# A change to a kernel

A Trainium2 kernel in Tile. Each change is traced through the code before it is run; then its result is given, and at the end why.

## The inputs

From the reference program:

~~~python
D_MODEL = 1024
BATCH = 1
SEQ = 256
DEPTH = 2
GRID_W = 64
CTX_LEN = 256
F32 = jnp.float32
EPS = 1e-6
NEG_INF = -1e30
HEAD_DIM = 64
ROPE_THETA = 10000.0
RET_HEADS = 4
RET_DK = 64
RET_DV = 128
RET_CHUNK = 128
WIN_HEADS = 8
WIN_KV_HEADS = 2
WINDOW = 128
WIN_BLOCK = 128
NA_HEADS = 8
NA_KH = 8
NA_KW = 16
NA_QCOLS = 16
NA_BAND = NA_QCOLS + NA_KW
GDN_HEADS = 4
GDN_DK = 128
GDN_DV = 128
GDN_CHUNK = 64
SHORT_CONV = 3
N_BRANCH = 4
BRANCH_W = 512
N_EXPERTS = 32
N_GROUPS = 8
EXPERTS_PER_GROUP = N_EXPERTS // N_GROUPS
TOP_K = 2
D_EXPERT = 512
MOE_BLOCK = 128
IN_NAMES = tuple(n for n, _ in IN_LAYOUT)
IN_OFFSETS = tuple(sum(w for _, w in IN_LAYOUT[:i + 1]) for i in range(len(IN_LAYOUT) - 1))
D_IN = sum(w for _, w in IN_LAYOUT)
GDN_QKV = 2 * GDN_HEADS * GDN_DK + GDN_HEADS * GDN_DV
kernel_name = 'hybrid_prefix_dit_retention_window_natten_gdn_moe'
~~~

The reference program's inputs, by name, type and shape:

~~~text
x: float32 [1, 256, 1024]
c: float32 [1, 1024]
ctx: float32 [1, 256, 1024]
c_ctx: float32 [1024]
w_mod: float32 [2, 1024, 6144]
b_mod: float32 [2, 6144]
norm1: float32 [2, 1024]
norm2: float32 [2, 1024]
w_in: float32 [2, 1024, 5904]
ret_decay: float32 [2, 2, 4]
ret_gn: float32 [2, 512]
win_qnorm: float32 [2, 64]
win_knorm: float32 [2, 64]
win_sink: float32 [2, 8]
na_qnorm: float32 [2, 64]
na_knorm: float32 [2, 64]
na_rpb: float32 [2, 8, 15, 31]
gdn_conv: float32 [2, 3, 1536]
gdn_a_log: float32 [2, 2, 4]
gdn_dt_bias: float32 [2, 2, 4]
gdn_norm: float32 [2, 128]
w_branch: float32 [2, 4, 512, 1024]
w_merge: float32 [2, 1024, 4096]
w_out: float32 [2, 1024, 1024]
w_router: float32 [1024, 32]
router_bias: float32 [32]
w_e_gate: float32 [2, 32, 1024, 512]
w_e_up: float32 [2, 32, 1024, 512]
w_e_down: float32 [2, 32, 512, 1024]
~~~

## The kernel

This version passes the check below. Parts that the changes do not touch are left out, as marked.

~~~python
import itertools
from collections import deque
from contextlib import ExitStack, contextmanager
import numpy as np
import concourse.bass as bass
from concourse import mybir
from concourse.bass import ds
F32 = mybir.dt.float32
F32R = mybir.dt.float32r
I32 = mybir.dt.int32
AF = mybir.ActivationFunctionType
OP = mybir.AluOpType
# ... lines 13 to 15 left out
D = 1024
# ... lines 17 to 21 left out
FKB, RKB, WLO = 152, 56, 32
FSEG = (16, 16, 16, 16, 8, 80)
RSEG = (16, 16, 8, 8, 8)
KB = lambda a, b: (a * 256, b * 256)
ZDENSE, ZIN, ZPRJ, ZRAW = KB(16, FKB), KB(16, 48), KB(103, FKB), KB(0, 16)
# ... lines 27 to 31 left out
ZW = (KB(16, 104), KB(16, 122))
ZMIX = (KB(104, FKB), KB(122, FKB))
ZYK = (KB(95, 103), KB(122, FKB))
# ... lines 35 to 46 left out
def shaped(v, shape):
    if len(shape) == 3:
        v = v.rearrange("p (a b) -> p a b", a=shape[1])
    elif len(shape) == 4:
        v = v.rearrange("p (a b c) -> p a b c", a=shape[1], b=shape[2])
    elif len(shape) == 5:
        v = v.rearrange("p (a b c d) -> p a b c d", a=shape[1], b=shape[2], c=shape[3])
    return v
class Arena:
    UNIT = 64
    def __init__(self, pool, segs, dt, name):
# ... lines 58 to 62 left out
        for i, (n, e) in enumerate(zip(segs, ends)):
            self.seg.append([int(e - n) // self.UNIT, int(e) // self.UNIT, None])
# ... lines 65 to 73 left out
    def alloc(self, shape, lo=0, hi=None, first=False):
        n = int(np.prod(shape[1:]))
        u = -(-n // self.UNIT)
        zone = ((lo, hi),) if isinstance(lo, int) else lo
        best = None
        for o in itertools.chain(*(range(a // self.UNIT, (self.n if b is None else b // self.UNIT) - u + 1)
                                   for a, b in zone)):
            if not any(a <= o and o + u <= b for a, b, _ in self.seg):
                continue
            m = 0
            for f in self.freed[o:o + u]:
                if f is None:
                    m = None
                    break
                m = max(m, f)
            if m is not None and (best is None or m < best[0]):
                best = (m, o)
                if m == 0 or first:
                    break
        assert best is not None, ("arena full", shape, sum(f is None for f in self.freed) * self.UNIT * 4 // 1024,
                                  len(self.live))
        o = best[1]
        for i in range(o, o + u):
            self.freed[i] = None
        a, t = next((a, t) for a, b, t in self.seg if a <= o < b)
        v = shaped(t[:, (o - a) * self.UNIT:(o - a) * self.UNIT + n], shape)
        self.live[id(v)] = (v, o, u, shape)
        return v
    def since(self, lo, n):
        return max(self.freed[lo // self.UNIT:(lo + n) // self.UNIT])
    def free(self, *views):
        for v in views:
            _, o, u, _ = self.live.pop(id(v))
            self.clock += 1
            for i in range(o, o + u):
                self.freed[i] = self.clock
class Net:
    def __init__(self, tc, ctx, a, dbg):
# ... lines 112 to 118 left out
        self.F = Arena(self.big, [k * 256 for k in FSEG], F32, "arenaF")
# ... lines 120 to 124 left out
        self.zone = ZDENSE
        self.pre = {}
        self.filler = iter(())
# ... lines 128 to 155 left out
    def consts(self):
# ... lines 157 to 190 left out
        self.xd = self.dram.tile([512, D], F32, name="xd")
# ... lines 192 to 206 left out
    def wsplit(self, src, eng=None):
# ... lines 208 to 211 left out
        for j in range(0, kk, h):
# ... lines 213 to 217 left out
            self.F.free(r)
# ... lines 219 to 221 left out
    def win_chunk(self, l, col, n, eng=None):
        if (l, col) not in self.pre:
            self.pre[l, col] = self.wsplit(self.a['w_in'][l].rearrange("(p k) n -> p k n", k=8)[:, :, col:col + n], eng)
        return self.pre.pop((l, col))
    def ahead(self, l, col, n, eng=None):
        self.pre[l, col] = self.win_chunk(l, col, n, eng)
    def mm3(self, ps, L, R, first, last):
        mm = self.nc.tensor.matmul
        mm(ps, L[0], R[0], start=first, stop=False)
        mm(ps, L[0], R[1], start=False, stop=False)
        return mm(ps, L[1], R[0], start=False, stop=last)
    def chunk(self, make, groups, reg):
        for n, (f, after) in enumerate(groups):
            ps = make()
            for k in range(8):
                m = self.mm3(ps, *f(k), k == 0, k == 7)
            with self.tc.issue_after(m.ins):
                after(ps)
            done = n == len(groups) - 1
            if done:
                self.R.free(*reg)
            yield done
    def run(self, work):
        for _ in work:
            pass
    def feed(self, n=1, whole=False):
        swap = lambda: (self.sects, self.tails)
        mine = swap()
        self.sects, self.tails = self.other
        while n > 0 or (whole and self.mid):
            done = next(self.rest, None)
            if done is None:
                break
            self.mid = not done
# ... lines 256 to 262 stand in the diff
        c0 = 2048 * r
        for j in range(4):
            b = a['b_mod'][l:l + 1, c0 + 512 * j:c0 + 512 * j + 512]
            nc.sync.dma_start(sb[32 * j:32 * j + 32], bass.AP(tensor=b.tensor, offset=b.offset, ap=[[0, 32], [1, 512]]))
# ... lines 267 to 278 stand in the diff
        if keep:
            self.mod0 = sb
        else:
            nc.sync.dma_start(self.modd[l][r], sb)
            self.F.free(sb)
        yield
    def fill(self):
        next(self.filler, None)
    def cols(self, l):
        nc = self.nc
        self.pcol = self.sm("pcol", (128, 48), 1)
        nc.sync.dma_start(self.pcol, self.a['pcol'][l])
        self.conv = self.sm("conv", (128, 12, 3), 1)
        self.tsc(self.conv.rearrange("p a b -> p (a b)"), self.pcol[:, 0:36], 0.5)
        mc = self.sm("mc", (128, 2, 2, 8), 1)
        if l:
            v = self.modd[l][0].rearrange("(w h z) (p k) -> h p w z k", w=2, h=2, k=8)
            for h in range(2):
                for s in range(2):
                    nc.sync.dma_start(mc[64 * h:64 * h + 64, s], v[h, :, :, s])
        else:
            ps = self.pst("pmc", 32).rearrange("p (k w s) -> p k w s", k=8, w=2)
            sb = self.mod0.rearrange("q (p k) -> q k p", k=8)
            for k in range(8):
                for h in range(2):
                    sel = self.ident.rearrange("p (w c) -> p w c", w=2)[:, :, 32 * h:32 * h + 2]
                    nc.tensor.matmul(ps[64 * h:64 * h + 64, k], sb[:, k], sel, start=True, stop=True)
            nc.vector.tensor_copy(mc, ps.rearrange("p k w s -> p s w k"))
            self.F.free(self.mod0)
        A = self.sm("A1", (128, 2, 8), 1)
        for s in range(2):
            self.stt(A[:, s], mc[:, 1 - s, 1], 1.0, self.pcol[:, 40:48], OP.add, OP.mult)
        self.mod1 = (A, mc)
    def rnorm(self, out, x):
        ss = self.sm("ss", (128, 2))
        self.nc.scalar.activation(out, x, AF.Square, accum_out=ss[:, 0:1])
        self.rsq(ss[:, 1:2], ss[:, 0:1], 1.0 / D, 1)
        self.tsc(out, x, ss[:, 1:2])
    def norm_x(self, x):
        nc = self.nc
        xT = self.big_(8, 512)
        for t in range(4):
            xx = x(t)
            sq = self.big_(D)
            self.rnorm(sq, xx)
            self.F.free(xx)
# ... lines 325 to 334 left out
            self.F.free(sq)
# ... lines 336 to 338 left out
    def hidden(self, l, xT):
# ... lines 340 to 355 left out
        self.F.free(xT)
    def norm_h(self, l, x, more):
# ... lines 358 to 361 left out
        with self.use(5):
            for t in range(4):
# ... lines 364 to 369 left out
                self.rsq(ss[:, 3:4], ss[:, 2:3], 1.0 / D, 1)
# ... lines 371 to 398 left out
    def step(self, new=None, first=False):
# ... lines 400 to 402 left out
        if started or (not first and hasattr(new, "__next__") and next(new, 0) is None):
            self.tails.append(new)
# ... lines 405 to 407 left out
    def projT(self, l, col, n, c0, sink, halves=False):
        w, reg = self.win_chunk(l, col, n)
        cs = [slice(m * 128, m * 128 + 128) for m in range(n // 128)]
        if halves:
            pp = [self.pdt() for _ in cs]
            for c, m in itertools.product((0, 256), range(len(pp))):
# ... lines 414 to 418 left out
            self.R.free(*reg)
            return
        self.run(self.chunk(lambda: self.pdt()[:, :512 - c0],
# ... lines 422 to 432 left out
    def use(self, bufs, *zone, first=False):
        self.sects.append((bufs, {}, zone or self.zone, first))
        yield
        for _, regions in self.sects.pop()[1].values():
            self.F.free(*regions)
    def rot(self, tag, n, bufs):
        _, rings, zone, first = self.sects[-1]
        if tag not in rings:
            rings[tag] = [0, [self.F.alloc((128, n), *zone, first=first) for _ in range(bufs)]]
# ... lines 442 to 444 left out
    def s2(self, name, shape=(128, 512)):
        return shaped(self.rot("s2", 512, self.sects[-1][0])[:, :int(np.prod(shape[1:]))], shape)
    def sm(self, name, shape, bufs=2):
# ... lines 448 to 450 left out
        return shaped(self.rot(name, n, bufs), shape)
    def big_(self, *shape):
        return self.F.alloc((128,) + shape, *self.zone)
# ... lines 454 to 471 left out
    def params(self, l):
# ... lines 473 to 490 left out
        wq, wk = prow[:, 32:96], prow[:, 96:160]
        self.tsc(wq, wq, 0.125)
# ... lines 493 to 496 left out
        for j, g in enumerate((wq, wk)):
# ... lines 498 to 519 left out
    def gdn_ab(self, l, tiles):
# ... lines 521 to 527 left out
        for n, (k, h) in enumerate(itertools.product(range(2), self.hT)):
# ... lines 529 to 599 left out
    def gdn(self, l, tiles):
# ... lines 601 to 607 left out
        def systems(hp, zone):
            with self.use(4, *zone):
                AT[hp], A[hp] = self.gdn_at(l, hp, tiles, P[hp][0])
            Y[hp] = self.gdn_inv(l, hp, AT[hp], zone)
        def solve(hp):
            self.feed(FD[l][hp], True)
            XX = self.gdn_xx(l, hp, *Y[hp])
            with self.use(4, *ZCH):
                self.gdn_lev(l, AT[hp], XX)
            self.F.free(AT[hp])
            self.nc.sync.dma_start(XX[:, 0][:, :, c2], A[hp][:, :, c2])
            return XX
        def scan(hp, XX):
            kq, kn, vn, rq, sg = P[hp]
            self.drain()
            o = self.F.alloc((128, 4, 2, 128), *ZCH, first=True)
            with self.use(4, *ZCH, first=True):
                self.gdn_scan(l, hp, tiles, kq, kn, vn, XX[:, 0], XX[:, 1], o)
            self.F.free(XX, kq, kn, vn)
            with self.use(4, *ZCH):
                self.gdn_fin(l, hp, tiles, o, rq, sg)
        proj(0)
        systems(0, ZCH)
        proj(1)
        XX = solve(0)
        systems(1, ZC2)
        scan(0, XX)
        scan(1, solve(1))
    def gdn_proj(self, l, hp, tiles):
        nc = self.nc
        c0 = 128 * tiles[0]
        zin = KB(16 + 16 * hp, 32 + 16 * hp)
        kq = self.F.alloc((128, 2, 4, 2, 128), *zin, first=True)
        kn = self.F.alloc((128, 4, 2, 128), *zin, first=True)
        vn = self.F.alloc((128, 4, 2, 128), *zin, first=True)
        rk = self.sm("rk", [128, 2, 4])
        rq = self.sm("rq", [128, 2, 4])
        ssk = self.sm("ssk", [128, 2, 4])
        ssq = self.sm("ssq", [128, 2, 4])
# ... lines 647 to 652 stand in the diff
            jk = self.sm("jk", (128, 128), 2)
            for c in range(4):
                nc.scalar.activation(jk, pt[:, c], AF.Square, accum_out=ssk[:, m, c:c + 1])
            self.rsq(rk[:, m], ssk[:, m], 1.0, 4)
            self.tt(kn[:, :, m], pt, rk[:, m][:, :, None].to_broadcast([128, 4, 128]), OP.mult)
            yield
            p2 = self.pkt("pkt2").rearrange("p (c n) -> p c n", c=4)
            for c in range(4):
                nc.tensor.transpose(p2[:, c], kn[:, c, m], self.ident)
            nc.scalar.activation(kq[:, m, :, 0], p2, AF.Copy)
# ... lines 663 to 674 stand in the diff
            for i, c in enumerate(tiles):
                nc.tensor.transpose(pt[:, i], q[:, i], self.ident)
                nc.scalar.activation(jk, pt[:, i], AF.Square, accum_out=ssq[:, m, c:c + 1])
            t0 = tiles[0]
            self.rsq(rq[:, m, t0:], ssq[:, m, t0:], 1.0, len(tiles))
            self.tsc(rq[:, m, t0:], rq[:, m, t0:], 128 ** -0.5)
        self.projT(l, OFF['gdn_k'] + 256 * hp, 256, 0, ksink, l == 1 and hp == 0)
        self.projT(l, OFF['gdn_v'] + 256 * hp, 256, 0, vsink)
        self.projT(l, OFF['gdn_q'] + 256 * hp, 256, c0, qsink)
        sg = self.dram.tile([128, 4, 256], F32, name=f"sg{l}{hp}")
        def gs(t, ps):
            g = self.s2("gsp", (128, 256))
            self.gate_sink(g, ps)
            nc.sync.dma_start(sg[:, t], g)
        self.run(self.projN(l, OFF['gdn_g'] + 256 * hp, 256, tiles, gs))
        self.drain()
        return kq, kn, vn, rq, sg
    def gdn_at(self, l, hp, tiles, kq):
        nc, G = self.nc, self.G
        AT = self.F.alloc((128, 2, 8, 128), *ZAT)
        aqd = self.dram.tile([128, 2, 8, 128], F32, name=f"aqd{l}{hp}")
        for c in range(4):
            pa = self.pst("pkk").rearrange("p (m n) -> p m n", m=2)
            for m in range(2):
                rhs = kq[:, m, c].rearrange("p a b -> p (a b)") if c in tiles else kq[:, m, c, 0]
                nc.tensor.matmul(pa[:, m, :rhs.shape[-1]], kq[:, m, c, 0], rhs, start=True, stop=True)
            pb = self.pst("pgb").rearrange("p (d m n) -> p d m n", d=2, m=2)
            dt = self.s2("dt", (128, 2, 2, 128))
            for d in range(2):
                for m in range(2):
                    s = 4 * c + 2 * hp + m
                    nc.tensor.transpose(pb[:, d, m], G['gc'][:, d, s:s + 1].to_broadcast([128, 128]), self.ident)
                    self.stt(dt[:, d, m], pb[:, d, m], G['gc'][:, d, s:s + 1],
                             self.m_slo if d == 0 else self.m_sup, OP.subtract, OP.add)
# ... lines 709 to 722 left out
    def gdn_inv(self, l, hp, AT, zone):
# ... lines 724 to 729 left out
        S, L = (self.F.alloc((128, 32, 32), *zone) for _ in range(2))
        Y, t = (self.F.alloc((128, 32, 16), *zone) for _ in range(2))
# ... lines 732 to 744 left out
        self.F.free(S, L)
        return Y, t
    def gdn_xx(self, l, hp, Y, t):
# ... lines 748 to 757 left out
        self.F.free(Y, t)
# ... lines 759 to 849 left out
                nc.tensor.matmul(pa[:, i], AQ[:, d, 2 * c + m], v1[:, i], start=True, stop=True)
                if step:
                    nc.tensor.matmul(pq[:, i], kq[:, m, c, 1], S[:, i], start=True, stop=True)
                oo = o[:, c, m]
                if (c, m) in seen:
                    self.tt(oo, oo, pa[:, i], OP.add)
                else:
                    nc.scalar.activation(oo, pa[:, i], AF.Copy)
                    seen.add((c, m))
                if step:
                    self.stt(oo, pq[:, i], G['eg'][:, d, s:s + 1], oo, OP.mult, OP.add)
            if step < 3:
                S = sn
    def gdn_fin(self, l, hp, tiles, o, rq, sg):
        nc = self.nc
        t0, nt = tiles[0], len(tiles)
        ss = self.sm("oss", [128, 3, 4, 2])
        for c in tiles:
            for m in range(2):
                jk = self.sm("jk", (128, 128), 2)
                nc.scalar.activation(jk, o[:, c, m], AF.Square, accum_out=ss[:, 0, c, m:m + 1])
        q, f, u = ss[:, 0, t0:], ss[:, 1, t0:], ss[:, 2, t0:]
        rv = rq[:, :, t0:].rearrange("p m c -> p c m")
        self.tt(u, rv, rv, OP.mult)
        self.tt(u, u, q, OP.mult)
        self.rsq(f.rearrange("p c m -> p (c m)"), u.rearrange("p c m -> p (c m)"), 1.0 / 128, 2 * nt)
        self.tt(f, f, rv, OP.mult)
        for c in tiles:
            for m in range(2):
                self.stt(o[:, c, m], o[:, c, m], ss[:, 1, c, m:m + 1], self.gnorm, OP.mult, OP.mult)
            of = o[:, c].rearrange("p m n -> p (m n)")
            g = self.s2("gld", (128, 256))
            nc.sync.dma_start(g, sg[:, c])
            self.tt(of, of, g, OP.mult, nc.gpsimd)
# ... lines 884 to 889 stand in the diff
                self.nc.tensor.transpose(pt[:, i], o[:, c, m], self.ident)
            self.yout(3, 2 * hp + m, 0, pt[:, :len(tiles)].rearrange("p c n -> p (c n)"), yo[:, m])
            yield
        self.F.free(o, yo)
    def ret_proj(self, l, tiles):
        nc = self.nc
        qkT = self.F.alloc((128, 2, 2, 512), *ZIN)
        v = self.F.alloc((128, 4, 512), *ZIN)
        sg = self.dram.tile([128, 4, 512], F32, name=f"rsg{l}")
        def qk_sink(j):
            def sink(t, ps):
                z = self.sm("zt", (128, 4, 64), 4)
                pv = ps.rearrange("p (h d) -> p h d", h=4)
                if t >= 2:
                    zz = self.s2("rzz", (128, 4, 64))
                    nc.scalar.activation(zz, pv, AF.Copy)
# ... lines 906 to 911 stand in the diff
                for m in range(2):
                    nc.tensor.transpose(pt[:, m], zf[:, m * 128:(m + 1) * 128], self.ident)
                dst = qkT[:, j, :, t * 128:(t + 1) * 128]
                if j == 0:
                    self.tsc(dst, pt, 0.125)
                else:
                    nc.vector.tensor_copy(dst, pt)
            return sink
        yield from self.projN(l, OFF['ret_q'], 256, tiles, qk_sink(0))
        yield from self.projN(l, OFF['ret_k'], 256, range(4), qk_sink(1))
        for h in range(2):
            yield from self.projN(l, OFF['ret_v'] + 256 * h, 256, range(4),
                                  lambda t, ps: nc.scalar.activation(v[:, t, 256 * h:256 * h + 256], ps, AF.Copy))
        for h in range(2):
            cs = slice(256 * h, 256 * h + 256)
            def gs(t, ps):
                g = self.s2("rgsp", (128, 256))
                self.gate_sink(g, ps)
                self.tt(g, g, self.rgn[:, cs], OP.mult, nc.gpsimd)
                nc.sync.dma_start(sg[:, t, cs], g)
            yield from self.projN(l, OFF['ret_g'] + 256 * h, 256, tiles, gs)
        self.drain()
        self.qkv = qkT, v, sg
    def ret_attn(self, l, tiles):
        nc = self.nc
        rx = self.sm("rx", (128, 3, 384), 1)
        x, pos, mneg = rx[:, 0], rx[:, 1], rx[:, 2]
        nc.gpsimd.iota(x, pattern=[[1, 384]], base=-128, channel_multiplier=-1, allow_small_or_imprecise_dtypes=True)
        self.tsc(pos, x, 0.0, op0=OP.max)
        self.tsc(mneg, x, -1.0, 0.0, OP.mult, OP.max)
        for h in range(4):
            self.step(self.ret_head(h, tiles, rx), True)
            self.feed(FT[tiles[0] // 2])
        self.drain()
        self.F.free(*self.qkv[:2])
    def ret_head(self, h, tiles, rx):
# ... lines 948 to 959 left out
        self.tt(T[:, 1], T[:, 1], e2, OP.add, nc.gpsimd)
        b = slice(64 * (h % 2), 64 * (h % 2) + 64)
        pair = h // 2
        sgl = self.s2("rsgl", (128, 4, 128))
        nc.sync.dma_start(sgl[:, tiles[0]:], sg[:, tiles[0]:, 128 * h:128 * h + 128])
        def scores(dst, jt, q0, tab):
            pq = self.pst("prs", 256)
            nc.tensor.matmul(pq, qkT[b, 1, pair, 128 * jt:128 * jt + 128], qkT[b, 0, pair, q0:q0 + 256],
                             start=True, stop=True)
            self.tt(dst[:, jt], pq, tab[:, 128 - 128 * (jt % 2):384 - 128 * (jt % 2)], OP.mult)
        sc = self.sm("rsc", (128, 4, 256), 2)
        for jt in range(4):
            scores(sc, jt, 256, T[:, 1 if jt < 2 else 0])
        if tiles[0] == 0:
            scc = self.s2("rscc", (128, 2, 256))
            for jt in range(2):
                scores(scc, jt, 0, T[:, 0])
        yield
        yn = self.sm("ryn", (128, 4, 128), 2)
        st = self.sm("rst", [128, 4, 6])
        mv = self.sm("rmv", [128, 4, 2])
        rs = self.sm("rrs", [128, 4])
        po = self.pst("pro").rearrange("p (t n) -> p t n", t=4)
        for t in tiles:
            lat = t >= 2
            js = range(4) if lat else range(2)
            src = sc if lat else scc
            for j in js:
                nc.tensor.matmul(po[:, t], src[:, j, 128 * (t % 2):128 * (t % 2) + 128],
                                 v[:, j, 128 * h:128 * h + 128], start=(j == 0), stop=(j == js[-1]))
            nc.vector.bn_stats(st[:, t], po[:, t])
            nc.vector.bn_aggr(mv[:, t], st[:, t])
        self.rsq(rs[:, tiles[0]:], mv[:, tiles[0]:, 1], 1.0, len(tiles))
# ... lines 993 to 998 stand in the diff
            nc.tensor.transpose(pt[:, i], yn[:, t], self.ident)
        self.yout(0, h, 0, pt[:, :len(tiles)].rearrange("p t n -> p (t n)"))
    def head_norm(self, ps, H, out_raw):
        nc = self.nc
        pv = self.s2("hraw", (128, H, 64))
        nc.scalar.activation(pv, ps.rearrange("p (h d) -> p h d", h=H), AF.Copy)
        sq = self.s2("hsq", (128, H, 64))
        nc.scalar.activation(sq, pv, AF.Square)
        ss = self.sm("hss", [128, 2, 4], 4)
        nc.vector.tensor_reduce(out=ss[:, 0, :H], in_=sq, axis=AX.X, op=OP.add)
        self.rsq(ss[:, 1, :H], ss[:, 0, :H], 1.0 / 64, H)
        self.tt(out_raw, pv, ss[:, 1, :H][:, :, None].to_broadcast([128, H, 64]), OP.mult)
    def stacked(self, t, pt, A=None, K=None, gain=None):
        nc = self.nc
        h = slice(0, 64), slice(64, 128)
        for e in range(2):
            own, oth = h[e], h[1 - e]
            p = pt[own]
            hi, lo = (A[own, e, :, t], A[oth, e, :, t]) if K is None else (K[0][own, e, :, t], K[1][own, :, t])
            if gain is None:
                nc.scalar.activation(hi, p, AF.Copy)
                self.tt(lo, p, asf(hi), OP.subtract)
            else:
                nc.scalar.activation(hi, p, AF.Copy, scale=gain[own])
                self.stt(lo, p, gain[own], asf(hi), OP.mult, OP.subtract)
            if K is not None:
                nc.gpsimd.tensor_copy(K[0][oth, e, :, t], asf(hi))
    def win_proj(self, l, tiles):
        nc = self.nc
        c0 = 128 * tiles[0]
        kh, kl = (self.F.alloc((128, 2, 1, 512), *ZWK) for _ in range(2))
        v = self.F.alloc((128, 4, 128), *self.zone, first=True)
        def ksink(t, ps):
# ... lines 1032 to 1041 left out
            yield
            yield
# ... lines 1044 to 1054 left out
        def qsink(A, name):
            def sink(t, ps):
# ... lines 1057 to 1063 left out
                yield
                yield
# ... lines 1066 to 1073 left out
        yield from self.projN(l, OFF['win_k'], 256, range(4), ksink)
        for g in range(2):
            A = self.F.alloc((128, 2, 2, 512 - c0), *ZWA[l][g])
            yield from self.projN(l, OFF['win_q'] + 256 * g, 256, tiles, qsink(A, f'win{g}'))
    def na_proj(self, l, tiles, half):
# ... lines 1079 to 1082 left out
        def sink(A, K, gc):
            def f(t, ps):
                z = self.sm("zt", (128, 4, 64), 4)
                self.head_norm(ps, 4, z)
                yield
                yield
# ... lines 1089 to 1095 left out
        yield from self.projN(l, OFF['na_q'] + 256 * half, 256, tiles, sink(A, None, 2))
        K = kh, kl = self.F.alloc((128, 2, 2, 512), *zk, first=True), self.F.alloc((128, 2, 512), *zl, first=True)
        yield from self.projN(l, OFF['na_k'] + 256 * half, 256, range(4), sink(None, K, 3))
        v = self.F.alloc((128, 4, 256), *self.zone, first=True)
# ... lines 1100 to 1103 left out
        yield from self.projN(l, OFF['na_v'] + 256 * half, 256, range(4), vsink)
# ... lines 1105 to 1117 left out
    def pair(self, l, win, half, st, c, c0, A, kh, kl, v):
# ... lines 1119 to 1128 left out
        for i, it in enumerate(its):
# ... lines 1130 to 1136 left out
            for e, ps in enumerate(pss):
# ... lines 1138 to 1157 left out
                P.append(p)
            yield
        PT = [self.sm(f"PT{e}", (128, 4, 2, 128), 1)[:, :nj] for e in range(2)]
        for i in range(2):
# ... lines 1162 to 1166 left out
            yield
        py = self.pst("py", 256)
# ... lines 1169 to 1174 left out
        if c and st:
            self.F.free(*((A, kh, kl, v) if half or not win else (A,)))
    def gates(self, l, tiles, i, qs):
# ... lines 1178 to 1181 left out
        for q in qs:
            wg, reg = self.wsplit(wm[:, :, i * D + q * 256:i * D + (q + 1) * 256])
# ... lines 1184 to 1188 left out
            yield from self.chunk(lambda: self.pdt("pgate")[:, :nt],
# ... lines 1190 to 1192 left out
    def ysplit(self, i, nt):
# ... lines 1194 to 1196 left out
        else:
            yr = self.big_(4, nt)
# ... lines 1199 to 1203 left out
        self.F.free(yr)
        return yh, yl
    def merge(self, l, tiles):
        nc, a = self.nc, self.a
        nt = 128 * len(tiles)
        acc = self.big_(8, nt)
        for n, i in enumerate((0, 1, 3, 2)):
            yh, yl = self.ysplit(i, nt)
            for q in range(4):
# ... lines 1213 to 1227 left out
                self.R.free(*reg)
            self.R.free(yh, yl)
        out = []
        for c in range(0, nt, 256):
# ... lines 1232 to 1235 left out
            out.append((hi, lo))
        self.F.free(acc)
        return out
    def prep2(self, l):
        nc, a = self.nc, self.a
        self.a2d = self.dram.tile([2, D], F32, name=f"a2d{l}")
# ... lines 1242 to 1246 left out
        for t, r, w in ((sc, 2, 0), (sh, 1, 1)):
            v = self.modd[l][r].rearrange("(w h z) (p k) -> w h p z k", w=2, h=2, k=8)
            for h in range(2):
                nc.sync.dma_start(t[64 * h:64 * h + 64], v[w, h, :, 0:2])
        for s in range(2):
            self.stt(sc[:, s], sc[:, s], 1.0, n2, OP.add, OP.mult)
        nc.sync.dma_start(self.a2d.rearrange("s (p k) -> p s k", k=8), sc)
        ps = self.pst("pbw")
        for k in range(8):
            nc.tensor.matmul(ps[:32, 0:2], wr[:, k], sh[:, :, k], start=(k == 0), stop=(k == 7))
        bw = self.sm("bwc", (128, 2), 1)
        nc.vector.tensor_copy(bw[:32], ps[:32, 0:2])
        pb = self.pst("pbw2")
        for s in range(2):
            nc.tensor.transpose(pb[:, 32 * s:32 * s + 32], bw[:32, s:s + 1].to_broadcast([32, 128]), self.ident[:32, :32])
        self.bw = self.sm("bw", (128, 2, 32), 1)
        nc.vector.tensor_copy(self.bw, pb[:, :64].rearrange("p (s n) -> p s n", s=2))
        self.wr = self.sm("wr", (128, 8, 32), 1)
        nc.sync.dma_start(self.wr, a['w_router'].rearrange("(k p) n -> p k n", p=128))
    def out_half(self, l, s, acc, x, rows, i0, last):
        nc, a = self.nc, self.a
        grow, A = rows
        wo = a['w_out'][l].rearrange("(k p) n -> p k n", p=128)
        xa = self.F.alloc((128, 2, D), *ZTR[l])
        ss = self.sm("ss2", (128, 2, 6))
        pl = [self.pst("plog", 32) for _ in range(2)]
        def sink(i, q, ps):
            cs = slice(q * 256, q * 256 + 256)
            tm = self.sm("otm", (128, 256), 3)
            xx = x[:, i0 + i, cs]
            self.stt(tm, ps, 0.5, grow[:, cs], OP.mult, OP.mult)
            eng = nc.vector if q == 3 and last else nc.gpsimd
            self.tt(xx, xx, tm, OP.add, eng)
# ... lines 1280 to 1285 stand in the diff
            hT = self.sm("hT2", (128, 2, 128), 3)
            nc.scalar.activation(hT, pt[:, :2], AF.Copy)
            yield
            for k in range(2):
                nc.tensor.matmul(pl[i], hT[:, k], self.wr[:, 2 * q + k], start=(q == 0 and k == 0),
                                 stop=(q == 3 and k == 1))
        for q in range(4):
            w, reg = self.wsplit(wo[:, :, q * 256:(q + 1) * 256])
            self.run(self.chunk(lambda: self.pdt("pout")[:, :256],
                                [(lambda k, i=i: ([v[:, k, 128 * i:128 * i + 128] for v in acc], w[k]),
                                  lambda ps, i=i: self.step(sink(i, q, ps))) for i in range(2)], reg))
        self.drain()
        self.F.free(grow, A)
        self.R.free(*acc)
        nc.vector.tensor_reduce(out=ss[:, :, 4], in_=ss[:, :, 0:4], axis=AX.X, op=OP.add)
        self.tsc(ss[:, :, 4], ss[:, :, 4], 1.0 / D, EPS, OP.mult, OP.add)
        self.tt(ss[:, :, 5], ss[:, :, 4], self.mhalf[:, :2], OP.pow, nc.gpsimd)
        return xa, ss, pl
    def row(self, l, stream, ch, zone=None):
        t = self.F.alloc((128, D), *(zone or self.zone))
        s = self.modd[l][ch // 2, 64 * (ch % 2) + 1 - stream:64 * (ch % 2) + 2 - stream]
        src = bass.AP(tensor=s.tensor, offset=s.offset, ap=[[0, 128], [32 * 512, 2], [1, 512]])
        self.nc.sync.dma_start(t.rearrange("p (j n) -> p j n", j=2), src)
        return t
    def dense(self, l):
        tiles = [0, 1, 2, 3] if l == 0 else [2, 3]
        nt = 128 * len(tiles)
        self.c0 = 128 * tiles[0]
        self.yd = [self.dram.tile([128, 4, nt], F32, name=f"y{i}{l}") for i in range(4)]
        self.thd = [self.dram.tile([128, 8, nt], F32, name=f"th{i}{l}") for i in range(4)]
        dense = self.use(5, *ZPRJ, first=True)
        dense.__enter__()
        self.aside = l == 0
        gates = [self.gates(l, tiles, i, range(4)) for i in range(3)]
        self.rest = itertools.chain(gates[0], gates[1], self.ret_proj(l, tiles))
        self.other = list(self.sects), []
        self.gdn(l, tiles)
        self.feed(FD[l][2])
# ... lines 1324 to 1330 stand in the diff
        self.rest = gates[2]
        with self.use(6, *ZRET):
            self.ret_attn(l, tiles)
        self.F.renew(3, F32R)
        self.feed(1 << 20)
        self.zone = ZATT
        self.yk = self.F.alloc((128, 4, nt), *ZYK[l])
        self.done = {}
        last = [self.gates(l, tiles, 3, (q,)) for q in range(4)]
        na = [self.na_proj(l, tiles, half) for half in range(2)]
        self.rest = itertools.chain(self.win_proj(l, tiles), *((na[0], na[1], *last) if l else
                                    (itertools.islice(na[0], 4), last[0], na[0], last[1], na[1], *last[2:])))
        with self.use(6, first=True):
            for name, n in zip(('win0', 'win1', 'na0', 'na1'), FG[l]):
                while name not in self.done:
                    self.feed()
                self.attn(l, tiles, name, n)
            self.drain()
        for i in FR:
            self.F.renew(i, F32)
        self.feed(1 << 20)
        for _ in self.filler:
            pass
        self.tap(f'na{l}', self.yk)
        for i, n in ((0, 'ret'), (1, 'win'), (3, 'gdn')):
            self.tap(f'{n}{l}', self.yd[i])
        self.R.free(*self.hT)
        dense.__exit__(None, None, None)
        self.aside = False
# ... lines 1360 to 1366 stand in the diff
        T = lambda shape, name: c.tile(shape, F32, name=name)
        self.iota = T([128, 256], "c_iota")
        nc.gpsimd.iota(self.iota, pattern=[[1, 256]], base=0, channel_multiplier=0, allow_small_or_imprecise_dtypes=True)
        self.slot = T([128, 16], "c_slot")
        nc.gpsimd.iota(self.slot, pattern=[[128, 16]], base=0, channel_multiplier=1, allow_small_or_imprecise_dtypes=True)
        self.desc = T([128, 32], "c_desc")
        nc.gpsimd.iota(self.desc, pattern=[[-1, 32]], base=32, channel_multiplier=0, allow_small_or_imprecise_dtypes=True)
        self.e64 = T([128, 32], "c_e64")
        nc.gpsimd.iota(self.e64, pattern=[[64, 32]], base=0, channel_multiplier=0, allow_small_or_imprecise_dtypes=True)
        self.g256 = T([128, 8], "c_g256")
        nc.gpsimd.iota(self.g256, pattern=[[256, 8]], base=0, channel_multiplier=0, allow_small_or_imprecise_dtypes=True)
        self.rb = T([128, 32], "c_rb")
    def route(self, l, tiles, acc, x, xload):
        nc = self.nc
        T = len(tiles)
        R = dict(hh=[], hl=[], pos=[self.sm(f"pos{k}", (128, T), 1) for k in range(2)],
                 w=[self.sm(f"wk{k}", (128, T), 1) for k in range(2)], oh=[], rk=[], P=None)
        self.prep2(l)
        rows = {}
        for n, i0 in enumerate(range(0, T, 2)):
            s = tiles[i0] // 2
            for i in (i0, i0 + 1):
                nc.sync.dma_start(x[:, i], xload(tiles[i]))
            A = self.F.alloc((128, D), *ZTR[l])
            v = self.a2d[1 - s:2 - s]
            rows[n] = self.row(l, s, 2, ZTR[l]), A
            nc.sync.dma_start(A, bass.AP(tensor=v.tensor, offset=v.offset, ap=[[0, 128], [1, D]]))
        for n, i0 in enumerate(range(0, T, 2)):
            s = tiles[i0] // 2
            B = self.row(l, s, 3)
            last = n == T // 2 - 1
            xa, ss, pl = self.out_half(l, s, acc[n], x, rows[n], i0, last)
            if last:
                R['first'] = self.gather0(R, T)
            chain, w = self.route_half(n, i0, s, ss, pl, R)
            if last:
# ... lines 1403 to 1405 left out
            hh, hl = (self.R.alloc((128, 2, D), 0, ZH[l][0] or WLO * 256) for _ in range(2))
            for i in range(2):
                h = xa[:, i]
                if last:
                    with self.tc.issue_after(chain):
# ... lines 1411 to 1415 left out
            R['hh'].append(hh)
            R['hl'].append(hl)
            for ks in ((slice(0, 4), slice(4, 8)) if last else (slice(0, 8),)):
                for i in range(2):
# ... lines 1420 to 1422 left out
                    self.tt(lp, hv, asf(hp), OP.subtract, nc.vector if last else nc.gpsimd)
            self.F.free(xa, B)
        R['late'] = w
        return R
    def route_half(self, n, i0, s, ss, pl, R):
# ... lines 1428 to 1463 left out
        M = S("M", 2, T, 32)
        chain = nc.vector.tensor_tensor(out=M[:, 0], in0=oh[0], in1=oh[1], op=OP.add).ins
# ... lines 1466 to 1488 left out
        R['oh'].append(oh)
        R['rk'].append(rk)
# ... lines 1491 to 1500 left out
        return chain, weights
# ... lines 1502 to 1544 left out
    def tok_rows(self, cols, T, zone, dst=None):
        nc = self.nc
        out = []
        for j, c in enumerate(cols):
# ... lines 1549 to 1551 left out
            r = dst[j] if dst else self.F.alloc((128, 128 * T), *zone)
            nc.scalar.activation(r, ps[:, :128 * T], AF.Copy)
            out.append(r)
# ... lines 1555 to 1559 left out
    def gather0(self, R, T):
# ... lines 1561 to 1565 left out
        def prod(kk, j, ts):
            hv = [[v.rearrange("q a (k p) -> q a k p", k=8) for v in R[k]] for k in ('hh', 'hl')]
            for t, h in itertools.product(ts, range(2)):
# ... lines 1569 to 1573 left out
        def part(*kks):
# ... lines 1575 to 1581 left out
            if kk == 3:
                self.R.free(OH)
# ... lines 1584 to 1588 left out
    def gather(self, R, T, pos, n):
# ... lines 1590 to 1605 left out
        self.R.free(OH)
        return XT
    def wslots(self, l):
# ... lines 1609 to 1611 left out
        self.wq = deque()
        slots = [(self.F, o) for o in range(ZW[l][0], ZW[l][1] - n + 1, n)]
        slots.sort(key=lambda v: self.F.since(v[1], n))
        for i in (3, 4):
            self.R.renew(i, F32)
        if l:
            self.R.renew(1, F32)
            slots += [(self.R, o) for o in range(ZH[l][0], ZH[l][1], n)]
        self.wreg = [(ar, ar.alloc(sh, o, o + n)) for ar, o in slots]
        once = []
        for ar, lo, hi in [(self.R, o * 256 - n, o * 256) for o in (RKB - 8, RKB)] + [(self.F, *ZRAW)]:
            v = ar.alloc(sh, lo, hi)
            self.once[id(v)] = ar
            once.append(v)
        reg = [v for _, v in self.wreg]
        late = 3 if l else 0
        self.wq += reg[:len(reg) - late] + once + reg[len(reg) - late:]
    def expert(self, l, name, e, k, half):
# ... lines 1630 to 1632 left out
        v = self.wq.popleft()
        t = shaped(v, (128, k // 2, 4096 // k))
        self.nc.sync.dma_start(t, src)
        return t, v
    def wfree(self, W):
        for _, v in W:
            if id(v) in self.once:
                ar = self.once.pop(id(v))
                ar.free(v)
# ... lines 1642 to 1644 left out
            else:
                self.wq.append(v)
# ... lines 1647 to 1652 left out
    def mlp(self, l, XT, es, rows, slotcol, parts, more=None):
# ... lines 1654 to 1669 left out
        yield
# ... lines 1671 to 1673 left out
        yield
# ... lines 1675 to 1681 left out
        yield
# ... lines 1683 to 1688 left out
        yield
        py = [self.pst("py") for _ in range(2)]
        for half in range(2):
            W = [self.expert(l, 'w_e_down', e, 4, half) for e, _ in es]
            for h in range(2):
                cs = slice(512 * h, 512 * h + 512)
                for k in range(2):
                    for j in range(len(es)):
                        self.pe(py[h][64 * j:64 * j + 64], aT[:, 2 * half + k, 64 * j:64 * j + 64],
                                W[j][0][:, k, cs], half == 0 and k == 0, half == 1 and k == 1)
            self.wfree(W)
        yh, yl = (self.R.alloc((128, D)) for _ in range(2))
        for h in range(2):
            cs = slice(512 * h, 512 * h + 512)
            nc.scalar.activation(yh[ps_, cs], py[h][ps_], AF.Copy)
            self.tt(yl[ps_, cs], py[h][ps_], asf(yh[ps_, cs]), OP.subtract)
        parts.append((OT, yh, yl))
    def combine(self, tiles, x, parts, g2, np_=128, last=False):
        nc = self.nc
        for i, t in enumerate(tiles):
            for h in range(2):
                cs = slice(512 * h, 512 * h + 512)
                ps = self.pkt("pcomb")
                q = [(OT, y) for OT, yh, yl in parts for y in (yh, yl)]
                for j, (OT, y) in enumerate(q):
                    self.pe(ps, OT[:np_, 128 * i:128 * i + 128], y[:np_, cs], j == 0, j == len(q) - 1)
                tm = self.s2("ctm")
                self.tt(tm, ps, g2[t // 2][:, cs], OP.mult)
                self.tt(x[:, i, cs], x[:, i, cs], tm, OP.add, nc.vector if last and h == 1 else nc.gpsimd)
        for p in parts:
            self.R.free(*p)
    def result(self, x):
        for t in range(2):
            self.nc.sync.dma_start(self.out[128 * t:128 * t + 128], x[:, t])
    def moe(self, l, tiles, acc, x, xload):
        nc, tc = self.nc, self.tc
        T = len(tiles)
# ... lines 1726 to 1731 stand in the diff
            pg = [self.sm(f"pg{k}", (128, 8, T), 1) for k in range(2)]
            for k in range(2):
                self.tt(pg[k], R['pos'][k][:, None, :].to_broadcast([128, 8, T]),
                        self.g256[:, :, None].to_broadcast([128, 8, T]), OP.subtract)
            more = lambda: part(2, 3)
            self.overflow(T, R)
        moe = self.use(4 - l)
        moe.__enter__()
        g2 = {s: self.row(l, s, 5) for s in ([0, 1] if l == 0 else [1])}
        rows = self.tok_rows(R['pos'] + R['w'], T, self.zone)
        prev = None
        parts = {}
        for p in range(17):
            cur = None
            if p < 16:
                if p and p % 2 == 0:
                    XT = self.gather(R, T, [pg[k][:, p // 2] for k in range(2)], 256)
                cur = self.mlp(l, XT, [(2 * p, 128 * (p % 2)), (2 * p + 1, 128 * (p % 2) + 64)], rows,
                               self.slot[:, p:p + 1], parts.setdefault(p // 2, []), more)
                more = None
                next(cur)
            if prev:
                next(prev)
            if cur:
                next(cur)
            if prev:
                self.run(prev)
            if cur:
                next(cur)
                if p % 2:
                    self.F.free(XT)
            if p and p % 2 == 0:
                self.combine(tiles, x, parts.pop(p // 2 - 1), g2, last=p == 16)
# ... lines 1765 to 1769 left out
        with tc.For_i(0, nblk, 1):
            ev = nc.values_load(ei[0:1, 0:1], engines=(mybir.EngineType.SP,), min_val=0, max_val=31)
            XT = self.gather(R, T, R['posv'], 64)
            v = self.wq.popleft()
# ... lines 1774 to 1776 left out
            self.run(self.mlp(l, XT, [(ev, 0)], vr + rows[2:], self.slot[:, 0:1], part))
            self.F.free(XT)
            self.wq.append(v)
# ... lines 1780 to 1787 left out
        self.F.free(*rows, *g2.values())
        self.R.free(*R['hh'], *R['hl'])
        for arena, v in self.wreg:
            arena.free(v)
# ... lines 1792 to 1794 left out
def body(tc, a, out, dbg=None):
    dbg = dbg or {}
    nc = tc.nc
    with ExitStack() as ctx:
# ... lines 1799 to 1804 left out
        def x0(t):
            v = net.big_(D)
# ... lines 1807 to 1809 left out
        net.run(net.mod(0, 0, keep=True))
# ... lines 1811 to 1818 left out
        net.zone = ZDENSE
        net.cols(1)
        net.norm_h(1, x, lambda: net.ahead(1, OFF['gdn_k'], 256))
        net.F.free(x)
# ... lines 1823 to 1859 left out
def kernel(**inputs):
# ... lines 1861 to 1870 left out
    out = nc.dram_tensor("out_0_dram", (256, D), F32, kind="ExternalOutput").ap()
# ... lines 1872 to 1874 left out
    return r.results[0]["out_0_dram"].reshape(1, 256, D)
~~~

## The check

Each version is built for the chip and then run in the instruction-level simulator with its race detector on. The run must end, and the outputs must be finite and agree with the reference within bounds. A version can fail by a data race, a semaphore race, a deadlock, NaN or inf, wrong values, a read of memory that it has not written, or a refusal by the build. The simulator fills memory that was never written with NaN and refuses most reads of bytes that still belong to an earlier tile. Tile gives a tile its slot at its first write; tiles of one tag take their slots in the order in which the code first writes them, while other ready work may be reordered; a deadlock over slots is found when the kernel is built. The race detector takes semaphore waits and drains, with what follows from them, as order. Queue order serves between TensorE's matmuls and transposes, except in the row-tile case below; on another engine it does not order a compute instruction's write after an earlier compute instruction's read, whatever the distance. It also counts as data races, when nothing orders them, two engines on one PSUM bank and 32-partition quadrant, reads included; two matmuls from different row tiles of one tiling mode into one bank and quadrant; and two Pool instructions in which different Q7 cores both read or both write the same 16 partitions, the cores being counted from each operand's start partition. A wait on an engine's compute instruction covers its earlier compute instructions. Most reads of SBUF or PSUM bytes last written under another tensor's name are refused, padding included.

## Change 1, to the kernel above

~~~diff
--- before.py
+++ after.py
@@ -256,7 +256,7 @@
             n -= 1
         self.other = swap()
         self.sects, self.tails = mine
-    def mod(self, l, r, zone=ZDENSE, keep=False):
+    def mod(self, l, r, zone=ZDENSE, keep=False, slots=None):
         nc, a = self.nc, self.a
         wm = a['w_mod'][l].rearrange("(p k) n -> p k n", k=8)
         sb = self.F.alloc((128, 512), *zone, first=True)
@@ -267,12 +267,16 @@
         for kk in range(4):
             ps = self.pkt("pmod")
             for k in range(2):
-                w = self.F.alloc((128, 4, 512), *zone)
+                v = slots.popleft() if slots else self.F.alloc((128, 2048), *zone)
+                w = shaped(v, (128, 4, 512))
                 nc.sync.dma_start(w, wm[:, 2 * kk + k, c0:c0 + 2048].rearrange("p (j n) -> p j n", j=4))
                 for j in range(4):
                     nc.tensor.matmul(ps[32 * j:32 * j + 32], self.sc[:, 2 * kk + k, :], w[:, j],
                                      start=(k == 0), stop=(k == 1))
-                self.F.free(w)
+                if slots:
+                    slots.append(v)
+                else:
+                    self.F.free(v)
             self.tt(sb, sb, ps, OP.add)
             if kk < 3:
                 yield
@@ -647,6 +651,7 @@
         def ksink(m, ps):
             kT = self.conv_silu(None, ps, 4 + 2 * hp + m, 512)
             yield
+            yield
             pt = self.pkt("pkt").rearrange("p (c n) -> p c n", c=4)
             for c in range(4):
                 nc.tensor.transpose(pt[:, c], kT[:, c * 128:(c + 1) * 128], self.ident)
@@ -663,12 +668,14 @@
         def vsink(m, ps):
             vT = self.conv_silu(None, ps, 8 + 2 * hp + m, 512)
             yield
+            yield
             pt = self.pkt("pvt").rearrange("p (c n) -> p c n", c=4)
             for c in range(4):
                 nc.tensor.transpose(pt[:, c], vT[:, c * 128:(c + 1) * 128], self.ident)
             nc.vector.tensor_copy(vn[:, :, m], pt)
         def qsink(m, ps):
             q = self.conv_silu(kq[:, m, tiles[0]:4, 1], ps, 2 * hp + m, 512 - c0)
+            yield
             yield
             pt = self.pkt("pqt").rearrange("p (c n) -> p c n", c=4)
             jk = self.sm("jk", (128, 128), 2)
@@ -884,6 +891,7 @@
         self.tails.append(self.gdn_tail(hp, tiles, o))
     def gdn_tail(self, hp, tiles, o):
         yo = self.F.alloc((128, 2, 128 * len(tiles)), *ZC2)
+        yield
         for m in range(2):
             pt = self.pst("pyt").rearrange("p (c n) -> p c n", c=4)
             for i, c in enumerate(tiles):
@@ -906,6 +914,7 @@
                     self.rope_apply(z, zz, (self.rtab[:, t - 2, 0], self.rtab[:, t - 2, 1]), 4)
                 else:
                     nc.scalar.activation(z, pv, AF.Copy)
+                yield
                 yield
                 pt = self.pkt("prt", 256).rearrange("p (m n) -> p m n", m=2)
                 zf = z.rearrange("p h d -> p (h d)")
@@ -993,6 +1002,7 @@
         for t in tiles:
             self.tsc(yn[:, t], po[:, t], mv[:, t, 0:1], rs[:, t:t + 1], OP.subtract, OP.mult)
             self.tt(yn[:, t], yn[:, t], sgl[:, t], OP.mult, nc.gpsimd)
+        yield
         yield
         pt = self.pst("pry").rearrange("p (t n) -> p t n", t=4)
         for i, t in enumerate(tiles):
@@ -1280,6 +1290,8 @@
             self.tt(xa[:, i, cs], xx, A[:, cs], OP.mult, eng)
             nc.scalar.activation(tm, xx, AF.Square, accum_out=ss[:, i, q:q + 1])
             yield
+            if not (last and q == 3):
+                yield
             pt = self.pkt("ph2").rearrange("p (k n) -> p k n", k=4)
             for k in range(2):
                 nc.tensor.transpose(pt[:, k], xa[:, i, 256 * q + 128 * k:256 * q + 128 * k + 128], self.ident)
@@ -1324,7 +1336,7 @@
         self.drain()
         self.feed(1 << 20)
         if l == 0:
-            self.filler = itertools.chain(*(self.mod(*q) for q in ((0, 1, ZPRJ), (0, 2, ZPRJ), (1, 0, ZPRJ), (1, 1, ZPRJ), (1, 2, ZPRJ))))
+            self.filler = itertools.chain(*(self.mod(*q) for q in ((0, 1, ZPRJ), (0, 2, ZPRJ), (1, 1, ZPRJ), (1, 2, ZPRJ))))
         for i in FR:
             if i != 3:
                 self.F.renew(i, F32R)
@@ -1360,7 +1372,7 @@
         self.zone = ZMIX[l]
         with self.use(1):
             acc = self.merge(l, tiles)
-        x = self.big_(len(tiles), D)
+        x = self.F.alloc((128, len(tiles), D), (FKB - 4 * len(tiles)) * 256, FKB * 256)
         return x, acc
     def moe_consts(self):
         nc, c = self.nc, self.cst
@@ -1726,6 +1738,8 @@
         with self.use(2):
             R = self.route(l, tiles, acc, x, xload)
             self.wslots(l)
+            if l == 0:
+                self.run(self.mod(1, 0, self.zone, slots=self.wq))
             XT, part, _ = R['first']
             part(0, 1)
             R['late']()
~~~

### Trace

1. The diff, hunk by hunk.
 - `mod`: a `slots` argument. Each 8 KiB weight block comes from a deque or from `F.alloc((128, 2048), *zone)`, seen as (128, 4, 512), and goes back to the deque or the arena.
 - `ksink`, `vsink`, `qsink` of `gdn_proj`: one more `yield` before the PSUM tile `pt`.
 - `gdn_tail`: one `yield` after `yo` is allocated.
 - `qk_sink` of `ret_proj`: a second `yield` between writing `z` (tag "zt", 4 bufs) and its transposes.
 - `ret_head`: a second `yield` between `yn` (tag "ryn", 2 bufs) and its transposes.
 - `out_half` sink: a second `yield` before "ph2", except for the last half at `q == 3`.
 - `dense`: `mod(1, 0)` leaves the filler.
 - `x`: pinned to the top of arena F.
 - `moe`: for l == 0, `mod(1, 0, self.zone, slots=self.wq)` runs straight after `wslots`.

2. Shapes in `mod`. `expert` pops `v` and takes `shaped(v, (128, k // 2, 4096 // k))`. With k = 4 that is (2, 1024), so a slot is 2-D with 2048 floats, and (128, 4, 512) fits. The fallback allocates 2048 floats, the same bytes as the former (4, 512). `wm[:, 2*kk+k, c0:c0+2048]` supplies 2048 columns, so all of `w` is written before a matmul reads it.

3. Deque by hand, l = 0. `ZW[0]` is 16..104 KiB, 88/8 = 11 slots, with `late = 0`. `wq` is 11 regular slots followed by 3 once-slots. `mod` makes 4 × 2 = 8 pops. Trip 1 pops slot 0, leaves 13, and `if slots:` is true, so slot 0 is appended. Trip 8 does the same with slot 7. Only F slots are touched, and no branch mixes: the deque never empties, so `F.free(v)` is never reached with a slot.
 Afterwards the order is regular 8..10, once ×3, regular 0..7. Does the changed order matter? `wfree` recognises a once-slot by `id(v)`, not by position; the object is the one popped and stays in the arena's live table. The once-slots are merely used and freed earlier by `mlp`. The tail of that branch is left out.

4. Operand type. Might a slot still be F32R, making the DMA a cast, which the Trainium skill allows only from GpSimd? `expert` loads the same slots from DRAM with `nc.sync.dma_start`, and `dense` renews `FR` to F32 before `merge`. The sync load from `w_mod` is the same kind of plain copy. Closed by `self.F.renew(i, F32)`.

5. Reuse of a slot. Slot 0 is read by `mod`'s matmuls and later overwritten by an expert load. Both accesses go through views of the same arena tile, so the dependency is seen and a wait is generated. The load is emitted after the matmuls, so program order is right.

6. Room for `sb` (2 KiB) in `self.zone`, 104..152 KiB. In `route`, `B = self.row(l, s, 3)` takes 4 KiB in that zone and the last pass ends with `self.F.free(xa, B)`. `wslots` then allocates only in ZW, ZRAW and R. A 4 KiB hole is free, so `sb` fits. The final `self.F.free(sb)` returns it.

7. PSUM in the moved `mod`: four "pmod" tiles through `pkt`, each read by `self.tt(sb, sb, ps, OP.add)` in the same trip. None is held across a yield. Outputs go to `ps[32*j:32*j+32]` with the first matmul of each group starting; each j is its own quadrant, which the Trainium skill's PSUM page treats as independent zero regions. Contraction covers all 128 partitions, so no row tiles arise.

8. Who reads `modd[1][0]`? `cols(1)` with `v = self.modd[l][0]`, called after layer 0. `row` with channels 2, 3, 5 reads r = 1, 1, 2, and `prep2` reads r = 2 and 1. Those stay in the filler and are exhausted by `for _ in self.filler`. The write of r = 0 in `moe(0)` precedes `cols(1)` and the DRAM tile gives the wait. `self.sc` is created in lines left out; whether it lives that long is not printed.

9. `x` for l = 0: (152 − 16)·256 .. 152·256 floats, exactly 16 KiB, inside the last segment (72..152). One offset fits, so it must be wholly free. `merge` frees `acc`, the `use(1)` rings are freed at exit, and `dense.__exit__` freed its own. For l = 1, 8 KiB at 144..152. The older `x` was freed by `net.F.free(x)` after `norm_h`. Whether `body` opens rings around `cols` is not printed; a live ring there would be "arena full". Nothing printed shows one.

10. `ret_head`. `step(..., True)` does not start the head through its second condition, so `first` evidently starts it ahead of the tails; the body is partly left out. At step h: head h scores, then tails in append order: h−3 transposes, h−2 idles, h−1 draws `yn`. "ryn" has two slots, and `yn(h−1)` takes the slot of `yn(h−3)`. Is it overwritten before it is read? With oldest first, h−3's `nc.tensor.transpose(pt[:, i], yn[:, t], ...)` is emitted earlier. In the drain, head 1 transposes, head 3 draws slot 1, then heads 2 and 3 finish. It closes on append order, with no slot to spare.

11. `out_half`, last half, item n = 2q + i. Normal item: transposes at n+2, matmul at n+3. q = 3: n+1 and n+2. For i = 0: q = 2 (n = 4) multiplies at step 7, q = 3 (n = 6) at step 8. For i = 1: n = 5 at 8, n = 7 at 9. So `stop` stays last in both `pl` groups. "hT2" has 3 slots: at step 7 item 4 reads slot 1, item 5 draws slot 2, item 6 slot 0; at step 8 items 5 and 6 read, then item 7 draws slot 1. No overwrite. In the first half every item has the same lag, which keeps order trivially. "otm" is used only before the first yield.

12. `qk_sink`: `z` drawn at step s, read at s+2, slot redrawn at s+4. Four bufs suffice. `zz` is consumed before the yield. `self.drain()` precedes `self.qkv = ...`. `na_proj` uses the same tag with the same lag, and `ret_proj` is drained before it starts.

13. `gdn_proj` sinks: `kT` and `vT` must survive one further sink's `conv_silu`. Its ring draws are left out; with five "s2" slots two draws per sink leave room, three might not. `q` lands in `kq`, which is no ring. `self.drain()` precedes the return, so `gdn_at` reads finished `kq`.

14. `gdn_tail`: `yo` and `o` live one step longer. The read of `o` is unaffected, since `o` is not freed before its transposes. For hp = 0, `scan` drains before allocating the next `o`; for hp = 1, `dense` drains after the feed. Whether `gdn_lev` needs those bytes sooner is in left-out lines.

15. Weighing. No printed line gives a fault. The riskiest new access is `yn` for head h−1 written into head h−3's slot, closed by the older tail being emitted first; next are the `mod` loads into expert slots, closed by rotation and tile tracking. The remaining doubt is the unseen draws of `conv_silu` and rings near 144..152 KiB. The forecast is that the version runs and agrees.

Verdict before the run: it passes the check (chance of passing: 77 in 100).

### Result

The version passed the check.

## Why change 1 passed

A near version produced NaN or inf:

~~~text
NonfiniteError: modd1_118 has 1024 nan elements, 100%
~~~

From that version to this one:

~~~diff
--- before.py
+++ after.py
@@ -1739,4 +1739,6 @@
             R = self.route(l, tiles, acc, x, xload)
             self.wslots(l)
+            if l == 0:
+                self.run(self.mod(1, 0, self.zone, slots=self.wq))
             XT, part, _ = R['first']
             part(0, 1)
~~~

The change removes `(1, 0, ZPRJ)` from the filler in `dense`, so the only remaining printed writer of `modd[1][0]` is the added `self.run(self.mod(1, 0, self.zone, slots=self.wq))`. Its last instruction is `nc.sync.dma_start(self.modd[l][r], sb)`, placed before layer 1's `cols(1)`, which reads `self.modd[l][0]`.

The near version differs only by lacking that call. No printed line then writes those bytes, and the simulator's NaN fill reaches the read. The message's 1024 elements match one load in `cols`: `v[h, :, :, s]` is 64 × 2 × 8 = 1024 values. The loads from `modd` in `prep2` have the same count, but they read r = 1 and 2, which the filler still writes. The message itself names only `modd1_118`, not the reading line.

The call itself holds because `ZW[0]` gives 11 slots and `once` adds 3. All 8 pops therefore find `slots` non-empty, and each ends in `slots.append(v)`. The 2 KiB `sb` fits in the 4 KiB that `self.F.free(xa, B)` returned from `B`. Later expert loads reuse the same arena tiles, where Tile tracks the accesses and makes the waits. The deciding rule, that bytes must be written before they are read, comes from the check's NaN fill.

The trace in hindsight. The forecast was right. Step 8 decided it: it named `cols(1)` as the reader of `modd[1][0]` and the write in `moe(0)` as coming before it. Steps 3 and 6 close the new call's slots and space. Recounted: 11 + 3 slots, 8 pops, `sb` 2 KiB against `B` 4 KiB, `x` 16 KiB at 136 to 152, and the last "hT2" draws of `out_half`.

Steps resting on left-out lines: 3 (the rest of `wfree`), 8 (life of `self.sc`), 9 (whether `body` opens rings), 10 and 11 (the order within `step`), 13 (`conv_silu` draws) and 14 (`gdn_lev`). The pass settles these for the simulator's check; it gives no order or space total, and no run here was on a chip.

To carry over. When a producer is moved out of a background queue, list every reader of its DRAM tile and confirm that the new call is emitted before the first one. Where it borrows slots from a deque, count the pops and confirm that each slot goes back.
